# A change to a kernel

A Trainium2 kernel in Tile. Each change is traced through the code before it is run; then its result is given, and at the end why.

## The inputs

From the reference program:

~~~python
D_MODEL = 1024
BATCH = 1
SEQ = 1024
DEPTH = 2
N_HEADS = 16
N_KV_HEADS = 2
HEAD_DIM = 64
GROUP = N_HEADS // N_KV_HEADS
ROT_DIM = HEAD_DIM // 4
ROPE_THETA = 500000.0
WINDOW = 128
BLOCK = 128
CONV_CH = D_MODEL // 2
CONV_WIDTH = 31
D_FF = -(-(8 * D_MODEL) // (3 * 256)) * 256
EPS = 1e-6
Q_W = N_HEADS * HEAD_DIM
KV_W = N_KV_HEADS * HEAD_DIM
IN_W = Q_W + 2 * KV_W + 2 * CONV_CH + 2 * D_MODEL
SPLITS = tuple(int(s) for s in np.cumsum([Q_W, KV_W, KV_W, CONV_CH, CONV_CH, D_MODEL])[:])
kernel_name = "hybrid_swa_sink_conformer_gated"
_drawn_inputs = setup_inputs
def setup_inputs(seed: int = 0) -> dict:
    key = jax.random.key(seed)
    ks = jax.random.split(key, 16)
    f32 = jnp.float32
    def nrm(k, shape, scale):
        return jax.random.normal(k, shape, f32) * scale
    return {
        "x": nrm(ks[0], (BATCH, SEQ, D_MODEL), 1.0),
        "norm_mix": 1.0 + nrm(ks[1], (DEPTH, D_MODEL), 0.02),
        "w_in": nrm(ks[2], (DEPTH, D_MODEL, IN_W), D_MODEL ** -0.5),
        "q_norm": 1.0 + nrm(ks[3], (DEPTH, HEAD_DIM), 0.02),
        "k_norm": 1.0 + nrm(ks[4], (DEPTH, HEAD_DIM), 0.02),
        "sinks": nrm(ks[5], (DEPTH, N_HEADS), 0.5),
        "conv_w": nrm(ks[6], (DEPTH, CONV_WIDTH, CONV_CH), CONV_WIDTH ** -0.5),
        "conv_b": nrm(ks[7], (DEPTH, CONV_CH), 0.02),
        "conv_ln_g": 1.0 + nrm(ks[8], (DEPTH, CONV_CH), 0.02),
        "conv_ln_b": nrm(ks[9], (DEPTH, CONV_CH), 0.02),
        "w_conv_out": nrm(ks[10], (DEPTH, CONV_CH, D_MODEL), CONV_CH ** -0.5),
        "w_out": nrm(ks[11], (DEPTH, D_MODEL, D_MODEL), D_MODEL ** -0.5),
        "norm_ffn": 1.0 + nrm(ks[12], (DEPTH, D_MODEL), 0.02),
        "w_gate_up": nrm(ks[13], (DEPTH, D_MODEL, 2 * D_FF), D_MODEL ** -0.5),
        "w_down": nrm(ks[14], (DEPTH, D_FF, D_MODEL), D_FF ** -0.5),
    }
def setup_inputs(seed=0):
    import zlib
    import numpy as np
    out = dict(_drawn_inputs(seed))
    spreads = {}
    factors = {'norm_mix': 4.544,
     'q_norm': 8.0,
     'k_norm': 8.0,
     'sinks': 28.707,
     'conv_b': 3.132,
     'conv_ln_g': 5.149,
     'conv_ln_b': 5.727,
     'norm_ffn': 2.893}
    for name, (base, spread) in spreads.items():
        noise = np.random.default_rng([zlib.crc32(name.encode()), seed]).standard_normal(out[name].shape)
        drawn = base * np.exp(spread * noise) if base else spread * noise
        out[name] = __import__('jax').numpy.asarray(drawn.astype(out[name].dtype))
    for name, factor in factors.items():
        out[name] = (out[name] * factor).astype(out[name].dtype)
    return out
~~~

## The kernel

This version passes the check below. Parts that the changes do not touch are left out, as marked.

~~~python
import heapq
import itertools
from contextlib import ExitStack
import numpy as np
import concourse.bass as bass
import concourse.tile as tile
from concourse import mybir
from concourse.masks import make_identity
from concourse._compat import with_exitstack
F32 = mybir.dt.float32
F32R = mybir.dt.float32r
U32 = mybir.dt.uint32
AF = mybir.ActivationFunctionType
ALU = mybir.AluOpType
AX = mybir.AxisListType
PSUM = bass.MemoryType.PSUM
DRAM = bass.MemoryType.DRAM
P = 128
T = 1024
D = 1024
DEPTH = 2
KD = D // P
NB = T // P
HD = 64
NH = 16
CC = 4
CW = 31
DFF = 2816
NF = DFF // P
EPS = 1e-6
NEG = -1.0e30
HALF = 512
V_GM = 0
V_GF = 8
V_GQ = 16
V_GK = 17
V_CB = 18
V_LG = 22
V_LB = 26
V_CWT = 30
V_SK = V_CWT + CC * CW
NV = V_SK + NH
W_Q, W_K, W_V, W_U, W_UG, W_GA, W_GB = 0, 8, 9, 10, 14, 18, 26
@with_exitstack
def trunk(ctx, tc, xT, win, wcv, wout, wgu, wdn, vecs, cosT, sinT, outT):
    nc = tc.nc
    def pool(name, bufs=1, space=None, stack=None, side=None):
        kw = dict(name=name, bufs=bufs, reuse_waits="tile")
        if side is not None:
            kw["side"] = side
        if space is not None:
            kw["space"] = space
        if space is DRAM:
            kw.pop("reuse_waits")
        return (stack or ctx).enter_context(tc.tile_pool(**kw))
    cst = pool("cst")
    tp = pool("t")
    sm = pool("sm", 2)
    dp = pool("dp", 1, DRAM)
    hlp = wp = psm = None
    order = ctx.enter_context(tc.manual_schedule(engines=MAN))
    ident = cst.tile([P, P], F32, name="ident")
    make_identity(nc, ident)
    onesD = cst.tile([P, 1], F32, name="onesD")
    nc.gpsimd.memset(onesD, 1.0 / D)
    onesC = cst.tile([P, 1], F32, name="onesC")
    nc.gpsimd.memset(onesC, 1.0 / HALF)
    onesmat = cst.tile([P, P], F32, name="onesmat")
    nc.gpsimd.memset(onesmat, 1.0)
    meanmat = cst.tile([P, P], F32, name="meanmat")
    nc.gpsimd.memset(meanmat, 1.0 / HALF)
    blk1 = cst.tile([P, 2], F32, name="blk1")
# ... lines 73 to 75 left out
    mprev = cst.tile([P, P], F32, name="mprev")
# ... lines 77 to 79 left out
    mneg = cst.tile([P, P], F32, name="mneg")
# ... lines 81 to 83 left out
    mhalf = cst.tile([P, 16], F32, name="mhalf")
    nc.gpsimd.memset(mhalf, -0.5)
    vec = []
    for l in range(DEPTH):
        v = cst.tile([P, NV], F32, name=f"vec{l}")
# ... lines 89 to 103 left out
    def fetch(limit=len(wseq)):
        limit = min(limit, wends[part[0]])
        while given[2] < limit and given[2] <= given[0] + AHEAD + 1:
            src, n = wseq[given[2]]
            raw = wp.tile([P, n], F32, tag="raw", bufs=WRAW, name="raw")
# ... lines 109 to 111 left out
        while given[1] < given[2] and given[1] <= given[0] + AHEAD:
            n = wseq[given[1]][1]
            raw = raws.pop(0)
            wh = wp.tile([P, n], F32R, tag="wh", bufs=WHI, name="wh")
            wl = wp.tile([P, n], F32R, tag="wl", bufs=WLO, name="wl")
# ... lines 117 to 120 left out
    def next_w():
        fetch()
        given[0] += 1
        return ready.pop(0)
    fw = fq = actd = tdn = sdn = None
    pieces = []
    def piece(src, n=HALF, eng=None):
        hi = fw.tile([P, n], F32R, tag="phi", bufs=NPC, name="phi")
        nc.scalar.copy(hi, src)
        lo = fw.tile([P, n], F32R, tag="plo", bufs=NPC, name="plo")
        (eng or nc.gpsimd).tensor_tensor(out=lo, in0=src, in1=hi.bitcast(F32), op=ALU.subtract)
        return hi, lo
    def wraw(src, n=KD * P):
        r = fw.tile([P, n], F32, tag="fraw", bufs=NRAW, name="fraw")
        nc.sync.dma_start(r, src)
        return r
    def fsum():
        return fw.tile([P, HALF], F32, tag="fs", bufs=4, name="fs")
    def stream(l):
# ... lines 140 to 162 left out
        for _, (a, ac), (b, bc) in DOWN:
            for p in range(NG):
                r = fw.tile([P, D], F32, tag="fraw", bufs=NRAW, name="fraw")
# ... lines 166 to 169 left out
    def ahead(n):
        while len(pieces) < n:
            p = next(fstream, None)
            if p is None:
                return
            pieces.append(p)
    def next_p():
        ahead(PAHEAD)
        return pieces.pop(0)
    clock = [0]
    events = []
    serial = itertools.count()
    def at(when, fn):
        heapq.heappush(events, (when, next(serial), fn))
    def after(n, fn):
        at(clock[0] + n, fn)
    busy = set()
    turn = [0]
    def when_free(bank, n, fn):
        def go():
            if bank in busy:
                after(0.25, go)
            else:
                fn()
        after(n, go)
    def tick():
        clock[0] += 1
        while events and events[0][0] <= clock[0]:
            heapq.heappop(events)[2]()
    def flush():
        while events:
            heapq.heappop(events)[2]()
    def mm3(ps, w, wc, x, first, last, ns=(0, 1)):
        wh, wl = w
        xh, xl = x
        for j, (a, b) in enumerate(((wh, xh), (wh, xl), (wl, xh))):
            for n in ns:
                sl = slice(n * HALF, (n + 1) * HALF)
                nc.tensor.matmul(ps[:, sl], a[:, wc], b[:, sl],
                                 start=first and j == 0, stop=last and j == 2)
    def pstile(wide=False):
        turn[0] = (turn[0] + 1) % 3 if wide else 0
        if wide and turn[0] == 2:
            return psm.tile([P, 4, 2 * P], F32, tag="S", bufs=1, name="ps").rearrange("p a b -> p (a b)")
        return psm.tile([P, T], F32, tag="ps", bufs=2, name="ps")
    def ps_pT(name):
        return psm.tile([P, HALF], F32, tag="pT", bufs=1, name=name)
    def ps_o(name):
        return psm.tile([P, HALF], F32, tag="po", bufs=1, name=name)
    def dense(xs, wide=False):
        w = next_w()
        ps = pstile(wide)
        n = len(xs)
        for k in range(n):
            mm3(ps, w, slice(k * P, (k + 1) * P), xs[k], k == 0, k == n - 1)
            if k < n - 1:
                tick()
        return ps
    def t4(name):
        return tp.tile([P, T], F32, tag="t4", bufs=T4, name=name)
    def pair(tag_i):
        h = hlp.tile([P, T], F32R, tag="hl", bufs=16, name=f"h{tag_i}")
        l_ = hlp.tile([P, T], F32R, tag="hl", bufs=16, name=f"l{tag_i}")
        return h, l_
    def split_plain(x, i):
        h, l_ = pair(i)
        nc.scalar.copy(h, x)
        nc.vector.tensor_tensor(out=l_, in0=x, in1=h.bitcast(F32), op=ALU.subtract)
        return h, l_
    def split_g(x, g, i):
        h, l_ = pair(i)
        nc.scalar.activation(h, x, AF.Copy, scale=g)
        nc.vector.scalar_tensor_tensor(out=l_, in0=x, scalar=g, in1=h.bitcast(F32),
                                       op0=ALU.mult, op1=ALU.subtract)
        return h, l_
    def sumsq(acc, x, e, first=False, add=None):
        sq = acc if e == 0 else t4("sq")
        if first:
            nc.gpsimd.tensor_tensor(out=sq, in0=x, in1=x, op=ALU.mult)
        else:
            nc.scalar.activation(sq, x, AF.Square)
        if e > 0:
            (add or nc.gpsimd).tensor_tensor(out=acc, in0=acc, in1=sq, op=ALU.add)
    def tokmean(pss, acc, ones):
        for b in range(NB):
            nc.tensor.matmul(pss[:, b:b + 1], acc[:, b * P:(b + 1) * P], ones, start=True, stop=True)
        return pss[:, 0:NB]
    def rsqrt_eps(pss, out):
        tmp = sm.tile([P, NB], F32, tag="rse", name="rse")
        nc.vector.tensor_scalar(out=tmp, in0=pss, scalar1=1.0, scalar2=EPS, op0=ALU.mult, op1=ALU.add)
        nc.gpsimd.tensor_tensor(out=out, in0=tmp, in1=mhalf[:, 0:NB], op=ALU.pow)
        return tmp
    def diag(r):
        dg = t4("dg")
        nc.vector.tensor_tensor(out=dg.rearrange("p (b c) -> p b c", b=NB),
                                in0=ident.unsqueeze(1).broadcast_to([P, NB, P]),
                                in1=r.unsqueeze(2).broadcast_to([P, NB, P]), op=ALU.mult)
        return dg
    def bcast_half(pb, dg, out, n):
        sl = slice(n * HALF, (n + 1) * HALF)
        nc.tensor.matmul(pb, onesmat, dg[:, sl], start=True, stop=True)
        nc.scalar.copy(out[:, sl], pb)
    xsp = None
    for l in range(DEPTH):
        vl = vec[l]
        def V(c, n=1):
            return vl[:, c:c + n]
# ... lines 277 to 279 left out
        if l == 0:
# ... lines 281 to 283 left out
            wp = pool("w", 1, None, rgt, "right")
            hlp = pool("hl", 1, None, rgt, "right")
            ins = ExitStack()
            ip = pool("ip", 1, None, ins)
            xin = [ip.tile([P, T], F32, name=f"xi{e}") for e in range(KD)]
            with tc.manual_schedule(engines={mybir.EngineType.SP}):
                fetch(1)
                for e in range(KD):
                    nc.sync.dma_start(xin[e], xT[e])
                    if e == 0:
                        fetch(2)
                nc.sync.dma_start(vec[1], vecs[1])
            for e in range(KD):
                x = xin[e]
                xs.append(split_g(x, V(V_GM + e), f"x{e}"))
                sumsq(acc, x, e, True, nc.vector)
            ins.close()
        mix = ExitStack()
        mp = pool("mp", 1, None, mix)
        ct = mp.tile([P, T], F32, name="ct")
        st_ = mp.tile([P, T], F32, name="st_")
        nc.sync.dma_start(ct, cosT)
        nc.sync.dma_start(st_, sinT)
        e64 = mp.tile([P, NB], F32, name="e64")
        R = mp.tile([P, T], F32, name="R")
        lsum = mp.tile([P, T], F32, name="lsum")
        yd = [dp.tile([P, T], F32, name=f"yd{l}_{c}") for c in range(CC)]
        zd = [dp.tile([P, T], F32, name=f"zd{l}_{c}") for c in range(CC)]
        mA = [dp.tile([P, T], F32, name=f"mA{l}_{i}") for i in range(8)]
        sB = [dp.tile([P, T], F32, name=f"sB{l}_{i}") for i in range(8)]
        att = ExitStack()
        ap_ = pool("ap", 1, None, att)
        rot = ap_.tile([P, T], F32, name="rot")
        nc.gpsimd.memset(rot, 0.0)
        def norm_a():
            rtok = sm.tile([P, NB], F32, tag="rtok", name="rtok")
            msx = rsqrt_eps(tokmean(ps_o("pss"), acc, onesD), rtok)
            nc.vector.tensor_scalar(out=e64, in0=msx, scalar1=HD * EPS, scalar2=None, op0=ALU.mult)
            dg = diag(rtok)
            [when_free('pT', 3 + 2 * n, lambda n=n: bcast_half(ps_pT("pb"), dg, R, n)) for n in range(2)]
        def inproj():
            return dense(xs)
        def rope(src):
            for h in range(2):
                o = h * HD
                nc.sync.dma_start(rot[o:o + 8], src[o + 8:o + 16])
                nc.sync.dma_start(rot[o + 8:o + 16], src[o:o + 8])
            nc.gpsimd.tensor_tensor(out=src, in0=src, in1=ct, op=ALU.mult)
            nc.gpsimd.tensor_tensor(out=rot, in0=rot, in1=st_, op=ALU.mult)
        def headnorm(sq, f):
            pss = ps_o("pssh")
            for b in range(NB):
                nc.tensor.matmul(pss[:, 2 * b:2 * b + 2], sq[:, b * P:(b + 1) * P], blk1,
                                 start=True, stop=True)
            ssb = sm.tile([P, NB, 2], F32, tag="ssb", name="ssb")
            nc.vector.tensor_tensor(out=ssb, in0=pss[:, 0:16].rearrange("p (b h) -> p b h", h=2),
                                    in1=e64.unsqueeze(2).broadcast_to([P, NB, 2]), op=ALU.add)
            nc.gpsimd.tensor_tensor(out=f, in0=ssb.rearrange("p b h -> p (b h)"), in1=mhalf, op=ALU.pow)
            return ssb
        def rope_add(src):
            nc.vector.tensor_tensor(out=src, in0=src, in1=rot, op=ALU.add)
        kh = [ap_.tile([P, T], F32R, name=f"kh{h}") for h in range(2)]
        kl = [ap_.tile([P, T], F32R, name=f"kl{h}") for h in range(2)]
        vv = ap_.tile([P, NB, 2, P], F32R, name="vv")
        def keys(ps):
            k32 = t4("k32")
            nc.scalar.activation(k32, ps, AF.Copy, scale=V(V_GK))
            sq = t4("sqh")
            nc.scalar.activation(sq, ps, AF.Square)
            after(1 if l else NA + 0.5, lambda: rope(k32))
            f8 = sm.tile([P, 16], F32, tag="f8", name="f8")
            def norm():
                fk = sm.tile([P, 16], F32, tag="fk", name="fk")
                headnorm(sq, fk)
                nc.vector.tensor_scalar(out=f8, in0=fk, scalar1=8.0, scalar2=None, op0=ALU.mult)
            def turn(g):
                pt = ps_pT("ptk")
                for b in range(4):
                    bb = 4 * g + b
                    nc.tensor.transpose(pt[:, b * P:(b + 1) * P], k32[:, bb * P:(bb + 1) * P], ident)
                kd = t4("kd")
                kdv = kd.rearrange("p (b h) -> p b h", b=8)
                for d in range(2):
                    nc.vector.tensor_tensor(
                        out=kdv[:, :, d * HD:(d + 1) * HD],
                        in0=pt.rearrange("p (b h) -> p b h", b=8),
                        in1=f8[:, 8 * g:8 * g + 8].unsqueeze(2).broadcast_to([P, 8, HD]), op=ALU.mult)
                when_free('po', 3, lambda: back(g, kdv, 0))
                when_free('po', 4, lambda: back(g, kdv, 1))
            def back(g, kdv, h):
                pk = ps_o("pk")
                for b in range(4):
                    nc.tensor.transpose(pk[:, b * P:(b + 1) * P], kdv[:, 2 * b + h, :], ident)
                sl = slice(g * HALF, (g + 1) * HALF)
                nc.scalar.copy(kh[h][:, sl], pk)
                nc.vector.tensor_tensor(out=kl[h][:, sl], in0=pk, in1=kh[h][:, sl].bitcast(F32),
                                        op=ALU.subtract)
# ... lines 381 to 387 left out
            def turn(g):
                pt = ps_pT("ptv")
                for b in range(4):
                    bb = 4 * g + b
                    nc.tensor.transpose(pt[:, b * P:(b + 1) * P], v32[:, bb * P:(bb + 1) * P], ident)
                ptv = pt.rearrange("p (b h d) -> p b h d", b=4, h=2)
                vs = vv[:, 4 * g:4 * g + 4]
                for h in range(2):
                    nc.scalar.copy(vs[:, :, h, 0:HD], ptv[:, :, h, :])
                    nc.vector.tensor_tensor(out=vs[:, :, h, HD:P], in0=ptv[:, :, h, :],
                                            in1=vs[:, :, h, 0:HD].bitcast(F32), op=ALU.subtract)
# ... lines 399 to 402 left out
        def conv_u(c, ps):
            ur = t4("ur")
            nc.vector.tensor_tensor(out=ur, in0=ps, in1=R, op=ALU.mult)
            held_u[c] = ur
        def conv_g(c, ps):
            ug = t4("ug")
            nc.vector.tensor_tensor(out=ug, in0=ps, in1=R, op=ALU.mult)
            nc.scalar.activation(ug, ug, AF.Sigmoid)
            a = ap_.tile([P, T + CW - 1], F32, tag="a", bufs=2, name="a")
            nc.gpsimd.memset(a[:, 0:CW - 1], 0.0)
            nc.gpsimd.tensor_tensor(out=a[:, CW - 1:], in0=held_u.pop(c), in1=ug, op=ALU.mult)
            after(6, lambda: avals.update({c: a}))
        def conv_taps():
            for c in range(CC):
# ... lines 417 to 420 left out
                y = ap_.tile([P, T], F32, tag="y", bufs=1, name="y")
# ... lines 422 to 438 left out
        def tap(when):
            if next(taps):
                conv_done[0] += 1
                when += TS
            else:
                when += 0.5
            if conv_done[0] < CC * CW:
                at(when, lambda: tap(when))
            else:
                when_free('pT', LN1, ln_mean)
        def ln_mean():
            ys = {}
            def load(c):
                ys[c] = ap_.tile([P, T], F32, tag="a", bufs=2, name="y")
                nc.sync.dma_start(ys[c], yd[c])
            def mean(n):
                sl = slice(n * HALF, (n + 1) * HALF)
                pb = ps_pT("pmu")
                nc.tensor.matmul(pb, meanmat, lsum[:, sl], start=True, stop=True)
                nc.scalar.copy(lsum[:, sl], pb)
            def center(c):
                y = ys[c]
                nc.vector.tensor_tensor(out=y, in0=y, in1=lsum, op=ALU.subtract)
                sq = s2 if c == 0 else t4("sq")
                nc.scalar.activation(sq, y, AF.Square)
                nc.sync.dma_start(yd[c], y)
                if c > 0:
                    after(2, lambda: nc.vector.tensor_tensor(out=s2, in0=s2, in1=sq, op=ALU.add))
                if c < 2:
                    load(c + 2)
            def var():
                rln = sm.tile([P, NB], F32, tag="rln", name="rln")
                rsqrt_eps(tokmean(ps_o("pssl"), s2, onesC), rln)
                load(0)
                load(1)
                def spread():
                    dg = diag(rln)
                    for n in range(2):
                        when_free('pT', 1.5 + 2 * n, lambda n=n: bcast_half(ps_pT("pb"), dg, lsum, n))
                after(4, spread)
                for c in range(CC):
                    after(10 + LC[c], lambda c=c: out(c))
            def out(c):
                y = ys[c]
                nc.vector.tensor_tensor(out=y, in0=y, in1=lsum, op=ALU.mult)
                nc.scalar.activation(y, y, AF.Silu, bias=V(V_LB + c), scale=V(V_LG + c))
                nc.sync.dma_start(zd[c], y)
                if c < 2:
                    load(c + 2)
            s2 = ap_.tile([P, T], F32, tag="y", bufs=1, name="s2")
            load(0)
            load(1)
            mean(0)
            when_free('pT', 2, lambda: mean(1))
            for c in range(CC):
                after(4 + LC[c], lambda c=c: center(c))
            when_free('po', 4 + LC[3] + 6, var)
        qready = {}
        def queries(i, ps):
            q32 = t4("q32")
            nc.scalar.activation(q32, ps, AF.Copy, scale=V(V_GQ))
            sq = t4("sqh")
            nc.scalar.activation(sq, ps, AF.Square)
            rope(q32)
            fq = sm.tile([P, 16], F32, tag="fq", bufs=3, name="fq")
            nfq = sm.tile([P, 16], F32, tag="nfq", bufs=3, name="nfq")
            sr = sm.tile([P, NB, 2], F32, tag="sr", bufs=3, name="sr")
            qs = [ap_.tile([P, T], F32R, tag="qs", bufs=QSB, name=f"qs{h}") for h in range(2)]
            def norm():
                ssb = headnorm(sq, fq)
                def finish():
                    nc.vector.tensor_scalar(out=nfq, in0=fq, scalar1=-1.0, scalar2=None, op0=ALU.mult)
                    nc.vector.tensor_tensor(out=sr.rearrange("p b h -> p (b h)"),
                                            in0=ssb.rearrange("p b h -> p (b h)"), in1=fq, op=ALU.mult)
                    nc.vector.tensor_tensor(
                        out=sr, in0=sr,
                        in1=V(V_SK + 2 * i, 2).unsqueeze(1).broadcast_to([P, NB, 2]), op=ALU.mult)
                after(5, finish)
            def split():
                rope_add(q32)
                for h in range(2):
                    hi = slice(h * HD, (h + 1) * HD)
                    lo = slice((1 - h) * HD, (2 - h) * HD)
                    nc.scalar.copy(qs[h][hi], q32[hi])
                for h in range(2):
                    hi = slice(h * HD, (h + 1) * HD)
                    lo = slice((1 - h) * HD, (2 - h) * HD)
                    after(1.5 + h, lambda hi=hi, lo=lo, h=h: nc.vector.tensor_tensor(
                        out=qs[h][lo], in0=q32[hi], in1=qs[h][hi].bitcast(F32), op=ALU.subtract))
            when_free('po', QN, norm)
            after(QSP, split)
            at(clock[0] + QSP + 3.2, lambda: qready.update({i: (fq, nfq, sr, qs)}))
        Av = {}
        def unit_s(i, j):
            fq, nfq, sr, qs = qready[i]
            hk = i // 4
            if j == 0:
                Av[i] = ap_.tile([P, T], F32, tag="A", bufs=AB, name="A")
            S = psm.tile([P, 4, 2 * P], F32, tag="S", bufs=1, name="S")
            for n in range(4):
                b, h = 2 * j + n // 2, n % 2
                qb = qs[h][:, b * P:(b + 1) * P]
                c0 = P if b == 0 else 0
                ks = slice(b * P - P + c0, (b + 1) * P)
                nc.tensor.matmul(S[:, n, c0:], qb, kh[hk][:, ks], start=True, stop=False)
                nc.tensor.matmul(S[:, n, c0:], qb, kl[hk][:, ks], start=False, stop=True)
            sc = ap_.tile([P, 4, P + 1], F32, tag="sc", bufs=SCB, name="sc")
            nc.gpsimd.tensor_copy(sc[:, :, P], sr[:, 2 * j:2 * j + 2].rearrange("p b h -> p (b h)"))
            f0 = 2 if j == 0 else 0
            nc.scalar.copy(sc[:, f0:, 0:P], S[:, f0:, P:])
            den = sm.tile([P, 4], F32, tag="den", bufs=3, name="den")
            def top():
                if j == 0:
                    nc.vector.tensor_tensor(out=sc[:, 0:2, 0:P], in0=S[:, 0:2, P:],
                                            in1=mneg.unsqueeze(1).broadcast_to([P, 2, P]), op=ALU.add)
                nc.vector.copy_predicated(
                    sc[:, f0:, 0:P], mprev.bitcast(U32).unsqueeze(1).broadcast_to([P, 4 - f0, P]),
                    S[:, f0:, 0:P])
                mx = sm.tile([P, 4], F32, tag="mx", name="mx")
                nc.vector.tensor_reduce(out=mx, in_=sc, axis=AX.X, op=ALU.max)
                nm = sm.tile([P, 4], F32, tag="nm", name="nm")
                nc.vector.tensor_tensor(out=nm, in0=mx, in1=nfq[:, 4 * j:4 * j + 4], op=ALU.mult)
                for n in range(4):
                    nc.scalar.activation(sc[:, n], sc[:, n], AF.Exp, bias=nm[:, n:n + 1],
                                         scale=fq[:, 4 * j + n:4 * j + n + 1], accum_out=den[:, n:n + 1])
            def norm():
                ri = sm.tile([P, 4], F32, tag="ri", name="ri")
                nc.vector.reciprocal(ri, den)
                for n in range(4):
                    nc.scalar.activation(sc[:, n, 0:P], sc[:, n, 0:P], AF.Copy, scale=ri[:, n:n + 1])
            after(T1, top)
            after(T2, norm)
            when_free('pT', TD, lambda: unit_t(i, j, sc))
        def unit_t(i, j, sc):
            busy.add('pT')
            pt = ps_pT("pT").rearrange("p (n q) -> p n q", n=4)
            for n in range(4):
                nc.tensor.transpose(pt[:, n], sc[:, n, 0:P], ident)
            ph = ap_.tile([P, 4, P], F32R, tag="ph", bufs=1, name="ph")
            nc.scalar.copy(ph, pt)
            pl = ap_.tile([P, 4, P], F32R, tag="pl", bufs=1, name="pl")
            after(0.6, lambda: masks(i, j, pt, ph, pl))
        def masks(i, j, pt, ph, pl):
            nc.vector.tensor_tensor(out=pl, in0=pt, in1=ph.bitcast(F32), op=ALU.subtract)
            busy.remove('pT')
            own = []
            for k, src in enumerate((ph, pl)):
                mo = ap_.tile([P, 4, P], F32R, tag=f"mo{k}", bufs=1, name="mo")
                nc.gpsimd.affine_select(out=mo, in_=src.bitcast(F32), pattern=[[0, 4], [1, P]],
                                        compare_op=ALU.is_ge, fill=0.0, base=0, channel_multiplier=-1)
                own.append(mo)
                nc.gpsimd.affine_select(out=src, in_=src.bitcast(F32), pattern=[[0, 4], [-1, P]],
                                        compare_op=ALU.is_gt, fill=0.0, base=0, channel_multiplier=1)
            when_free('po', AD - 0.6, lambda: unit_o(i, j, own, (ph, pl)))
        def unit_o(i, j, own, prv):
            hk = i // 4
            A = Av[i]
# ... lines 596 to 607 left out
            sh = sm.tile([P, 2, P], F32, tag="sh", bufs=1, name="sh")
# ... lines 609 to 611 left out
            def add():
                for h in range(2):
                    hs = slice(h * HD, (h + 1) * HD)
                    nc.vector.tensor_tensor(out=av[hs], in0=pov[hs, :, h, :], in1=sh[hs], op=ALU.add)
                busy.remove('po')
                done_o.add((i, j))
            after(1.2, add)
        gheld = {}
        def gate(ps):
            g = t4("g")
            nc.vector.tensor_tensor(out=g, in0=ps, in1=R, op=ALU.mult)
            nc.scalar.activation(g, g, AF.Sigmoid)
            return g
        done_o = set()
        def mul_a(i):
            if (i, 3) not in done_o:
                after(1, lambda: mul_a(i))
                return
            g = gheld.pop(i)
            nc.gpsimd.tensor_tensor(out=g, in0=g, in1=Av.pop(i), op=ALU.mult)
            nc.sync.dma_start(mA[i], g)
        wk, wv = next_w(), next_w()
        psk = pstile()
        psv = psm.tile([P, 4, 2 * P], F32, tag="S", bufs=1, name="psv").rearrange("p a b -> p (a b)")
# ... lines 636 to 650 left out
        def project(j):
            ps = inproj()
            if j < W_K:
                queries(j, ps)
            elif W_U <= j < W_UG:
                conv_u(j - W_U, ps)
            elif W_UG <= j < W_GA:
                conv_g(j - W_UG, ps)
            elif W_GA <= j < W_GB:
                gheld[j - W_GA] = gate(ps)
                mul_a(j - W_GA)
            else:
                nc.sync.dma_start(sB[j - W_GB], gate(ps))
        for idx, j in enumerate(INPROJ[2:-TAIL]):
            if idx == 0:
                after(NV_, lambda: values(psv))
            project(j)
            if idx == 1:
                tap(clock[0] + 2)
            if idx == 2:
                start = clock[0] + S0
                for n in range(32):
                    at(start + SP * n, lambda n=n: unit_s(n // 4, n % 4))
# ... lines 674 to 682 left out
        for c in range(CC):
            z = zp.tile([P, T], F32, tag="z", bufs=4, name="z")
            nc.sync.dma_start(z, zd[c])
            zh = zp.tile([P, T], F32R, name=f"zh{c}")
            nc.scalar.copy(zh, z)
            zl = zp.tile([P, T], F32R, name=f"zl{c}")
            nc.vector.tensor_tensor(out=zl, in0=z, in1=zh.bitcast(F32), op=ALU.subtract)
            zs.append((zh, zl))
        for j in INPROJ[-TAIL:]:
            project(j)
            tick()
        ms = []
        for i in range(8):
            ga = zp.tile([P, T], F32, tag="ga", bufs=3, name="ga")
            nc.sync.dma_start(ga, mA[i])
            gb = zp.tile([P, T], F32, tag="gb", bufs=3, name="gb")
# ... lines 699 to 710 left out
        xacc = [xp.tile([P, T], F32, name=f"xa{e}") for e in range(KD)]
        xsp = [dp.tile([P, T], F32, name=f"xs{l}_{e}") for e in range(KD)]
        actd = [dp.tile([P, T], F32, name=f"act{l}_{f}") for f in range(NF)]
        tdn = [dp.tile([P, T], F32, name=f"td{l}_{f}") for f in range(NF)]
        sdn = [dp.tile([P, D], F32, name=f"sd{l}_{f}") for f in range(NF)]
# ... lines 716 to 728 left out
        def bank(name="b"):
            return fps.tile([P, HALF], F32, tag="b", bufs=8, name=name)
        def prod(ps, a, ai, bh, bl, first, last):
            ah, al = a
            for j, (w, x) in enumerate(((ah, bh), (ah, bl), (al, bh))):
                nc.tensor.matmul(ps, w[:, ai * P:(ai + 1) * P], x, start=first and j == 0,
                                 stop=last and j == 2, skip_group_check=True)
        def prod4(ps, a, b, first, last):
            for k in range(4):
                prod(ps, a, k, b[0][:, k], b[1][:, k], first and k == 0, last and k == 3)
        bp = pool("bp", 1, None, rgt, "right")
        B = {}
        for n in ("11", "21", "22"):
            B[n] = [bp.tile([P, 4, HALF], F32R, name=f"B{n}{w}") for w in "hl"]
# ... lines 743 to 745 left out
        B["12"] = [b12p.tile([P, 4, HALF], F32R, name=f"B12{w}") for w in "hl"]
# ... lines 747 to 759 left out
        R = fp.tile([P, T], F32, name="R")
        def fnorm():
            rtok = sm.tile([P, NB], F32, tag="rtok", name="rtok")
            rsqrt_eps(tokmean(bank("pss"), acc, onesD), rtok)
            dg = diag(rtok)
            for n in range(2):
                after(4 + 2 * n, lambda n=n: bcast_half(bank("pb"), dg, R, n))
# ... lines 767 to 788 left out
        def subs(*ops):
            for o, x, y in ops:
                nc.vector.tensor_tensor(out=o, in0=x, in1=y, op=ALU.subtract)
        def finish(f, g, u, sl=slice(0, T)):
            nc.scalar.activation(g[:, sl], g[:, sl], AF.Silu)
            nc.gpsimd.tensor_tensor(out=g[:, sl], in0=g[:, sl], in1=u[:, sl], op=ALU.mult)
            if sl.stop < T:
                return
            nc.sync.dma_start(actd[f], g)
            if f < NG:
                first.append(g)
                return
            a, b = first.pop(), g
            def late():
                subs((b[:, h1], b[:, h1], a[:, h0]), (b[:, h0], b[:, h1], b[:, h0]))
                nc.sync.dma_start(tdn[f - NG], a)
                nc.sync.dma_start(tdn[f], b)
            after(3, lambda: subs((a[:, h0], a[:, h1], a[:, h0]), (a[:, h1], b[:, h1], a[:, h1])))
            after(4, late)
        def block_sums(p, when):
            lo, up = (fq.tile([P, D], F32, tag=f"dw{k}", bufs=1, name="dw") for k in range(2))
            nc.sync.dma_start(lo, wdn[l, p])
            nc.sync.dma_start(up, wdn[l, p + NG])
            def last():
                subs((up[:, h0], up[:, h0], lo[:, h0]))
                nc.sync.dma_start(sdn[p], lo)
                nc.sync.dma_start(sdn[p + NG], up)
            after(when[0], lambda: nc.vector.tensor_tensor(out=up[:, h1], in0=lo[:, h1], in1=up[:, h1], op=ALU.add))
            after(when[1], lambda: subs((lo[:, h1], lo[:, h0], lo[:, h1])))
            after(when[2], lambda: subs((lo[:, h0], up[:, h1], lo[:, h0])))
            after(when[3], last)
        h0, h1 = slice(0, HALF), slice(HALF, T)
        for n in ("t1", "t2", "t3", "t4"):
            B[n] = [btp.tile([P, 4, HALF], F32R, name=f"B{n}{w}") for w in "hl"]
# ... lines 823 to 843 left out
        fq = pool("fq", 1, None, fst)
        def half(name):
            return fq.tile([P, HALF], F32, tag="c", bufs=4, name=name)
        dve = ExitStack()
        dve.enter_context(tc.manual_schedule(engines={mybir.EngineType.DVE}))
        add = lambda o, x, y, op=ALU.add: nc.vector.tensor_tensor(out=o, in0=x, in1=y, op=op)
# ... lines 850 to 894 left out
        dst = ExitStack()
# ... lines 896 to 898 left out
        if not last:
            wp = pool("w", 1, None, rgt, "right")
            hlp = pool("hl", 1, None, rgt, "right")
            xnx = [dp.tile([P, T], F32, name=f"xn{e}") for e in range(KD)]
# ... lines 903 to 906 left out
        us = [da.tile([P, HALF], F32, name=f"us{e}") for e in range(4)]
        u3 = [da.tile([P, HALF], F32, name=f"u3{e}") for e in range(4)]
        begun = set()
        def half_of(e, n):
            x = da.tile([P, HALF], F32, tag="x", bufs=6, name="x")
            nc.sync.dma_start(x, xsp[e][:, hv[n]])
            return x
# ... lines 914 to 955 left out
        for n, (name, _, _) in enumerate(DOWN):
# ... lines 957 to 978 left out
NG = NF // 2
FORD = [f for p in range(NG) for f in (p, p + NG)]
DOWN = [("p1", (0, (0, 0)), (0, (0, 0))), ("p6", (1, (0, 0)), (1, (1, 1))), ("p2", (0, (1, 0)), (0, (1, 0))),
        ("p7", (1, (0, 1)), (1, (0, 1))), ("p5", (1, (1, 1)), (1, (0, 0))), ("p4", (0, (1, 1)), (1, (1, 0))),
        ("p3", (1, (1, 0)), (0, (1, 1)))]
HALVES = {"p2": (0, 0), "p5": (4, 1), "p4": (4, 0), "p3": (0, 1)}
NCL = 2
NPC = 7
PAHEAD = 5
NRAW = 4
FL = 3
_u = [W_U + c for c in range(CC)]
_ug = [W_UG + c for c in range(CC)]
_ga = [W_GA + i for i in range(8)]
_gb = [W_GB + i for i in range(8)]
INPROJ = [W_K, W_V, _u[0], _ug[0], 0, _u[1], _ug[1], 1, _gb[0], _u[2], 2, _ug[2], _ga[0], 3, _gb[1], _ga[1],
          4, _u[3], _ga[2], 5, _ug[3], _ga[3], 6, _gb[2], _ga[4], 7, _gb[3], _ga[5], _gb[4], _gb[5],
          _ga[6], _ga[7], _gb[6], _gb[7]]
_E = mybir.EngineType
MAN = {_E.PE}
AB = 2
AHEAD = 1
TD, AD = 7.5, 5.5
S0 = 16
SP = 6.0
TAIL = 2
T1, T2, SCB = 2.2, 3.5, 2
QSP = 7
TS = 1.42
LN1 = 7
LC = (0, 2, 7, 9)
NA = 2
NV_ = 7
FN = 6
QN = 5
QSB = 4
WRAW, WHI, WLO, T4 = 2, 3, 2, 4
def _tables():
    inv = (500000.0 ** (-np.arange(0, 16, 2) / 16)).astype(np.float32)
    ang = np.arange(T, dtype=np.float32)[:, None] * inv[None, :]
    c = np.cos(ang.astype(np.float64)).astype(np.float32).T
    s = np.sin(ang.astype(np.float64)).astype(np.float32).T
    ct = np.ones((P, T), np.float32)
    st = np.zeros((P, T), np.float32)
    for o in (0, HD):
        ct[o:o + 8] = c
        ct[o + 8:o + 16] = c
        st[o:o + 8] = -s
        st[o + 8:o + 16] = s
    return ct, st
def _tiles(w, k, n):
    L = w.shape[0]
    return np.ascontiguousarray(
        w.reshape(L, k, P, n, P).transpose(0, 3, 2, 1, 4).reshape(L, n, P, k * P))
def _layout(i):
    i = {k: np.asarray(v) for k, v in i.items()}
    vecs = np.zeros((DEPTH, P, NV), np.float32)
    for l in range(DEPTH):
        v = vecs[l]
        v[:, V_GM:V_GM + 8] = i["norm_mix"][l].reshape(8, P).T
        v[:, V_GF:V_GF + 8] = i["norm_ffn"][l].reshape(8, P).T
        v[:, V_GQ] = np.tile(i["q_norm"][l], 2)
        v[:, V_GK] = np.tile(i["k_norm"][l], 2)
        v[:, V_CB:V_CB + CC] = i["conv_b"][l].reshape(CC, P).T
        v[:, V_LG:V_LG + CC] = i["conv_ln_g"][l].reshape(CC, P).T
        v[:, V_LB:V_LB + CC] = i["conv_ln_b"][l].reshape(CC, P).T
        v[:, V_CWT:V_CWT + CC * CW] = i["conv_w"][l].reshape(CW, CC, P).transpose(2, 1, 0).reshape(P, CC * CW)
        v[:, V_SK:V_SK + NH] = np.broadcast_to(i["sinks"][l][None, :], (P, NH))
    ct, st = _tables()
    return dict(
        xT=np.ascontiguousarray(i["x"][0].T).reshape(KD, P, T),
        win=_tiles(i["w_in"], KD, 34),
        wcv=_tiles(i["w_conv_out"], CC, 8),
        wout=_tiles(i["w_out"], KD, 8),
        wgu=_tiles(i["w_gate_up"], KD, 2 * NF),
        wdn=np.ascontiguousarray(i["w_down"]).reshape(DEPTH, NF, P, D),
        vecs=vecs, cosT=ct, sinT=st,
    )
def kernel(**inputs):
    import concourse.bacc as _bacc
    from concourse.bass_utils import run_bass_kernel_spmd as _run
    nc = _bacc.Bacc("TRN2", target_bir_lowering=False, num_devices=1)
    arrays = _layout(inputs)
    args = {}
    for name, a in arrays.items():
        args[name] = nc.dram_tensor(name, a.shape, F32, kind="ExternalInput").ap()
    args["outT"] = nc.dram_tensor("outT", (KD, P, T), F32, kind="ExternalOutput").ap()
    with tile.TileContext(nc, schedule_with_timeline_sim=True) as tc:
        trunk(tc, **args)
    r = _run(nc, [arrays], core_ids=[0])
    return np.ascontiguousarray(r.results[0]["outT"].reshape(D, T).T).reshape(1, T, D)
~~~

## The check

Each version is built for the chip and then run in the instruction-level simulator with its race detector on. The run must end, and the outputs must be finite and agree with the reference within bounds. A version can fail by a data race, a semaphore race, a deadlock, NaN or inf, wrong values, a read of memory that it has not written, or a refusal by the build. The simulator fills memory that was never written with NaN and refuses most reads of bytes that still belong to an earlier tile. Tile gives a tile its slot at its first write; tiles of one tag take their slots in the order in which the code first writes them, while other ready work may be reordered; a deadlock over slots is found when the kernel is built.

## Change 1, to the kernel above

~~~diff
--- before.py
+++ after.py
@@ -33,16 +33,17 @@
 V_GM = 0
 V_GF = 8
 V_GQ = 16
-V_GK = 17
-V_CB = 18
-V_LG = 22
-V_LB = 26
-V_CWT = 30
+V_GK = 20
+V_CB = 21
+V_LG = 25
+V_LB = 29
+V_CWT = 33
 V_SK = V_CWT + CC * CW
-NV = V_SK + NH
+V_IN = V_SK + NH
+NV = V_IN + 4 * 8
 W_Q, W_K, W_V, W_U, W_UG, W_GA, W_GB = 0, 8, 9, 10, 14, 18, 26
 @with_exitstack
-def trunk(ctx, tc, xT, win, wcv, wout, wgu, wdn, vecs, cosT, sinT, outT):
+def trunk(ctx, tc, xT, win, wcv, wout, wgu, wdn, vecs, cosT, sinT, cosQ, sinQ, outT):
     nc = tc.nc
     def pool(name, bufs=1, space=None, stack=None, side=None):
         kw = dict(name=name, bufs=bufs, reuse_waits="tile")
@@ -300,10 +301,6 @@
             ins.close()
         mix = ExitStack()
         mp = pool("mp", 1, None, mix)
-        ct = mp.tile([P, T], F32, name="ct")
-        st_ = mp.tile([P, T], F32, name="st_")
-        nc.sync.dma_start(ct, cosT)
-        nc.sync.dma_start(st_, sinT)
         e64 = mp.tile([P, NB], F32, name="e64")
         R = mp.tile([P, T], F32, name="R")
         lsum = mp.tile([P, T], F32, name="lsum")
@@ -311,6 +308,8 @@
         zd = [dp.tile([P, T], F32, name=f"zd{l}_{c}") for c in range(CC)]
         mA = [dp.tile([P, T], F32, name=f"mA{l}_{i}") for i in range(8)]
         sB = [dp.tile([P, T], F32, name=f"sB{l}_{i}") for i in range(8)]
+        qr = [dp.tile([2, 2, 8, 8, T], F32, name=f"qr{l}_{g}") for g in range(2)]
+        qn = [dp.tile([2, 3 * P, T], F32, name=f"qn{l}_{g}") for g in range(2)]
         att = ExitStack()
         ap_ = pool("ap", 1, None, att)
         rot = ap_.tile([P, T], F32, name="rot")
@@ -323,23 +322,22 @@
             [when_free('pT', 3 + 2 * n, lambda n=n: bcast_half(ps_pT("pb"), dg, R, n)) for n in range(2)]
         def inproj():
             return dense(xs)
-        def rope(src):
-            for h in range(2):
-                o = h * HD
-                nc.sync.dma_start(rot[o:o + 8], src[o + 8:o + 16])
-                nc.sync.dma_start(rot[o + 8:o + 16], src[o:o + 8])
-            nc.gpsimd.tensor_tensor(out=src, in0=src, in1=ct, op=ALU.mult)
-            nc.gpsimd.tensor_tensor(out=rot, in0=rot, in1=st_, op=ALU.mult)
-        def headnorm(sq, f):
+        def tables(cos, sin):
+            ts = [ap_.tile([P, T], F32, tag="A", bufs=AB, name=n) for n in ("ct", "st_")]
+            nc.sync.dma_start(ts[0], cos)
+            nc.sync.dma_start(ts[1], sin)
+            return ts
+        def rope(src, swaps, ts):
+            for o, i, n in swaps:
+                nc.sync.dma_start(rot[o:o + n], src[i:i + n])
+            nc.gpsimd.tensor_tensor(out=src, in0=src, in1=ts[0], op=ALU.mult)
+            nc.gpsimd.tensor_tensor(out=rot, in0=rot, in1=ts[1], op=ALU.mult)
+        def headnorm(sq, ones, n):
             pss = ps_o("pssh")
             for b in range(NB):
-                nc.tensor.matmul(pss[:, 2 * b:2 * b + 2], sq[:, b * P:(b + 1) * P], blk1,
+                nc.tensor.matmul(pss[:, n * b:n * b + n], sq[:, b * P:(b + 1) * P], ones,
                                  start=True, stop=True)
-            ssb = sm.tile([P, NB, 2], F32, tag="ssb", name="ssb")
-            nc.vector.tensor_tensor(out=ssb, in0=pss[:, 0:16].rearrange("p (b h) -> p b h", h=2),
-                                    in1=e64.unsqueeze(2).broadcast_to([P, NB, 2]), op=ALU.add)
-            nc.gpsimd.tensor_tensor(out=f, in0=ssb.rearrange("p b h -> p (b h)"), in1=mhalf, op=ALU.pow)
-            return ssb
+            return pss[:, 0:n * NB].rearrange("p (b h) -> p b h", h=n)
         def rope_add(src):
             nc.vector.tensor_tensor(out=src, in0=src, in1=rot, op=ALU.add)
         kh = [ap_.tile([P, T], F32R, name=f"kh{h}") for h in range(2)]
@@ -350,11 +348,16 @@
             nc.scalar.activation(k32, ps, AF.Copy, scale=V(V_GK))
             sq = t4("sqh")
             nc.scalar.activation(sq, ps, AF.Square)
-            after(1 if l else NA + 0.5, lambda: rope(k32))
+            ts = tables(cosT, sinT)
+            swaps = [(h * HD + a, h * HD + b, 8) for h in range(2) for a, b in ((0, 8), (8, 0))]
+            after(1 if l else NA + 0.5, lambda: rope(k32, swaps, ts))
             f8 = sm.tile([P, 16], F32, tag="f8", name="f8")
             def norm():
                 fk = sm.tile([P, 16], F32, tag="fk", name="fk")
-                headnorm(sq, fk)
+                ssb = sm.tile([P, NB, 2], F32, tag="ssb", name="ssb")
+                nc.vector.tensor_tensor(out=ssb, in0=headnorm(sq, blk1, 2),
+                                        in1=e64.unsqueeze(2).broadcast_to([P, NB, 2]), op=ALU.add)
+                nc.gpsimd.tensor_tensor(out=fk, in0=ssb.rearrange("p b h -> p (b h)"), in1=mhalf, op=ALU.pow)
                 nc.vector.tensor_scalar(out=f8, in0=fk, scalar1=8.0, scalar2=None, op0=ALU.mult)
             def turn(g):
                 pt = ps_pT("ptk")
@@ -494,40 +497,73 @@
                 after(4 + LC[c], lambda c=c: center(c))
             when_free('po', 4 + LC[3] + 6, var)
         qready = {}
-        def queries(i, ps):
-            q32 = t4("q32")
-            nc.scalar.activation(q32, ps, AF.Copy, scale=V(V_GQ))
+        ssq = {}
+        qtab = []
+        start = [None]
+        def queries(t, ps):
+            g, m = t // 4, t % 4
+            gain = V(V_GQ + m)
+            if t == 0:
+                qtab.extend(tables(cosQ, sinQ))
             sq = t4("sqh")
-            nc.scalar.activation(sq, ps, AF.Square)
-            rope(q32)
+            hi, lo = (ap_.tile([P, T], F32R, tag=f"q{w}", bufs=1, name=f"q{w}") for w in "hl")
+            def store():
+                for w, x in enumerate((hi, lo)):
+                    dst = qn[g][w, (m - 1) * P:m * P] if m else qr[g][w].rearrange("s h r t -> (s h r) t")
+                    nc.sync.dma_start(dst, x.bitcast(F32))
+            if m:
+                nc.scalar.activation(hi, ps, AF.Copy, scale=gain)
+                nc.scalar.activation(sq, ps, AF.Square)
+                nc.vector.scalar_tensor_tensor(out=lo, in0=ps, scalar=gain, in1=hi.bitcast(F32),
+                                               op0=ALU.mult, op1=ALU.subtract)
+                store()
+            else:
+                q32 = t4("q32")
+                nc.scalar.activation(q32, ps, AF.Copy, scale=gain)
+                nc.scalar.activation(sq, ps, AF.Square)
+                rope(q32, [(0, HD, HD), (HD, 0, HD)], qtab)
+                def split():
+                    rope_add(q32)
+                    nc.scalar.copy(hi, q32)
+                    after(1.5, low)
+                def low():
+                    nc.vector.tensor_tensor(out=lo, in0=q32, in1=hi.bitcast(F32), op=ALU.subtract)
+                    store()
+                after(QSP, split)
+            def norm():
+                pss = headnorm(sq, V(V_IN + 8 * m, 8), 8)
+                if m == 0:
+                    ssq[g] = sm.tile([P, NB, 8], F32, tag="ssq", bufs=2, name="ssq")
+                    base = e64.unsqueeze(2).broadcast_to([P, NB, 8])
+                else:
+                    base = ssq[g]
+                nc.vector.tensor_tensor(out=ssq[g], in0=pss, in1=base, op=ALU.add)
+                for i in ((), (0,), (1,), (2, 3))[m]:
+                    at(max(clock[0] + 1, start[0] + 4 * SP * (4 * g + i - 1)), lambda i=i: factors(g, i))
+            when_free('po', QN, norm)
+        def factors(g, p):
+            i = 4 * g + p
             fq = sm.tile([P, 16], F32, tag="fq", bufs=3, name="fq")
             nfq = sm.tile([P, 16], F32, tag="nfq", bufs=3, name="nfq")
             sr = sm.tile([P, NB, 2], F32, tag="sr", bufs=3, name="sr")
+            own = ssq[g][:, :, 2 * p:2 * p + 2]
+            fv = fq.rearrange("p (b h) -> p b h", h=2)
+            nc.gpsimd.tensor_tensor(out=fv, in0=own, in1=mhalf.rearrange("p (b h) -> p b h", h=2), op=ALU.pow)
             qs = [ap_.tile([P, T], F32R, tag="qs", bufs=QSB, name=f"qs{h}") for h in range(2)]
-            def norm():
-                ssb = headnorm(sq, fq)
-                def finish():
-                    nc.vector.tensor_scalar(out=nfq, in0=fq, scalar1=-1.0, scalar2=None, op0=ALU.mult)
-                    nc.vector.tensor_tensor(out=sr.rearrange("p b h -> p (b h)"),
-                                            in0=ssb.rearrange("p b h -> p (b h)"), in1=fq, op=ALU.mult)
-                    nc.vector.tensor_tensor(
-                        out=sr, in0=sr,
-                        in1=V(V_SK + 2 * i, 2).unsqueeze(1).broadcast_to([P, NB, 2]), op=ALU.mult)
-                after(5, finish)
-            def split():
-                rope_add(q32)
-                for h in range(2):
-                    hi = slice(h * HD, (h + 1) * HD)
-                    lo = slice((1 - h) * HD, (2 - h) * HD)
-                    nc.scalar.copy(qs[h][hi], q32[hi])
-                for h in range(2):
-                    hi = slice(h * HD, (h + 1) * HD)
-                    lo = slice((1 - h) * HD, (2 - h) * HD)
-                    after(1.5 + h, lambda hi=hi, lo=lo, h=h: nc.vector.tensor_tensor(
-                        out=qs[h][lo], in0=q32[hi], in1=qs[h][hi].bitcast(F32), op=ALU.subtract))
-            when_free('po', QN, norm)
-            after(QSP, split)
-            at(clock[0] + QSP + 3.2, lambda: qready.update({i: (fq, nfq, sr, qs)}))
+            for h in range(2):
+                hh = 2 * p + h
+                for w in range(2):
+                    q = qs[h].bitcast(F32)
+                    nc.sync.dma_start(q[w * HD:w * HD + 16], qr[g][w, :, hh])
+                    nc.sync.dma_start(q[w * HD + 16:(w + 1) * HD], qn[g][w, hh * 48:(hh + 1) * 48])
+            def finish():
+                nc.vector.tensor_scalar(out=nfq, in0=fq, scalar1=-1.0, scalar2=None, op0=ALU.mult)
+                nc.vector.tensor_tensor(out=sr, in0=own, in1=fv, op=ALU.mult)
+                nc.vector.tensor_tensor(
+                    out=sr, in0=sr,
+                    in1=V(V_SK + 2 * i, 2).unsqueeze(1).broadcast_to([P, NB, 2]), op=ALU.mult)
+            after(4, finish)
+            at(clock[0] + 5, lambda: qready.update({i: (fq, nfq, sr, qs)}))
         Av = {}
         def unit_s(i, j):
             fq, nfq, sr, qs = qready[i]
@@ -667,10 +703,10 @@
             project(j)
             if idx == 1:
                 tap(clock[0] + 2)
-            if idx == 2:
-                start = clock[0] + S0
+            if j == W_Q + 1:
+                start[0] = clock[0] + S0
                 for n in range(32):
-                    at(start + SP * n, lambda n=n: unit_s(n // 4, n % 4))
+                    at(start[0] + SP * n, lambda n=n: unit_s(n // 4, n % 4))
             tick()
         while events:
             tick()
@@ -991,16 +1027,16 @@
 _ug = [W_UG + c for c in range(CC)]
 _ga = [W_GA + i for i in range(8)]
 _gb = [W_GB + i for i in range(8)]
-INPROJ = [W_K, W_V, _u[0], _ug[0], 0, _u[1], _ug[1], 1, _gb[0], _u[2], 2, _ug[2], _ga[0], 3, _gb[1], _ga[1],
-          4, _u[3], _ga[2], 5, _ug[3], _ga[3], 6, _gb[2], _ga[4], 7, _gb[3], _ga[5], _gb[4], _gb[5],
+INPROJ = [W_K, W_V, _u[0], _ug[0], 0, 4, 1, _u[1], _ug[1], 2, _gb[0], 3, _u[2], _ug[2], _ga[0], 5, _ga[1],
+          _u[3], _ug[3], 6, _ga[2], 7, _gb[1], _ga[3], _gb[2], _ga[4], _gb[3], _gb[4], _ga[5], _gb[5],
           _ga[6], _ga[7], _gb[6], _gb[7]]
 _E = mybir.EngineType
 MAN = {_E.PE}
 AB = 2
 AHEAD = 1
 TD, AD = 7.5, 5.5
-S0 = 16
-SP = 6.0
+S0 = 13
+SP = 5.6
 TAIL = 2
 T1, T2, SCB = 2.2, 3.5, 2
 QSP = 7
@@ -1025,7 +1061,16 @@
         ct[o + 8:o + 16] = c
         st[o:o + 8] = -s
         st[o + 8:o + 16] = s
-    return ct, st
+    cq, sq = np.tile(c, (16, 1)), np.tile(s, (16, 1))
+    sq[:HD] *= -1
+    return ct, st, cq, sq
+def _query_rows():
+    r = np.arange(NH * HD).reshape(2, 8, HD)
+    out = []
+    for g in range(2):
+        out.append(r[g][:, :16].reshape(8, 2, 8).transpose(1, 0, 2).ravel())
+        out.append(r[g][:, 16:].ravel())
+    return np.concatenate(out)
 def _tiles(w, k, n):
     L = w.shape[0]
     return np.ascontiguousarray(
@@ -1033,26 +1078,31 @@
 def _layout(i):
     i = {k: np.asarray(v) for k, v in i.items()}
     vecs = np.zeros((DEPTH, P, NV), np.float32)
+    rows = _query_rows()
     for l in range(DEPTH):
         v = vecs[l]
         v[:, V_GM:V_GM + 8] = i["norm_mix"][l].reshape(8, P).T
         v[:, V_GF:V_GF + 8] = i["norm_ffn"][l].reshape(8, P).T
-        v[:, V_GQ] = np.tile(i["q_norm"][l], 2)
+        for m in range(4):
+            v[:, V_GQ + m] = i["q_norm"][l][rows[m * P:(m + 1) * P] % HD]
+            v[:, V_IN + 8 * m:V_IN + 8 * m + 8] = rows[m * P:(m + 1) * P, None] // HD == np.arange(8)
         v[:, V_GK] = np.tile(i["k_norm"][l], 2)
         v[:, V_CB:V_CB + CC] = i["conv_b"][l].reshape(CC, P).T
         v[:, V_LG:V_LG + CC] = i["conv_ln_g"][l].reshape(CC, P).T
         v[:, V_LB:V_LB + CC] = i["conv_ln_b"][l].reshape(CC, P).T
         v[:, V_CWT:V_CWT + CC * CW] = i["conv_w"][l].reshape(CW, CC, P).transpose(2, 1, 0).reshape(P, CC * CW)
         v[:, V_SK:V_SK + NH] = np.broadcast_to(i["sinks"][l][None, :], (P, NH))
-    ct, st = _tables()
+    ct, st, cq, sq = _tables()
+    win = i["w_in"].copy()
+    win[:, :, :NH * HD] = win[:, :, rows]
     return dict(
         xT=np.ascontiguousarray(i["x"][0].T).reshape(KD, P, T),
-        win=_tiles(i["w_in"], KD, 34),
+        win=_tiles(win, KD, 34),
         wcv=_tiles(i["w_conv_out"], CC, 8),
         wout=_tiles(i["w_out"], KD, 8),
         wgu=_tiles(i["w_gate_up"], KD, 2 * NF),
         wdn=np.ascontiguousarray(i["w_down"]).reshape(DEPTH, NF, P, D),
-        vecs=vecs, cosT=ct, sinT=st,
+        vecs=vecs, cosT=ct, sinT=st, cosQ=cq, sinQ=sq,
     )
 def kernel(**inputs):
     import concourse.bacc as _bacc
~~~

### Trace

1. The diff in order.
 - `V_GQ` widens to 4 columns (16 to 19), later offsets move by 3, and `V_IN` adds 32; `NV` goes from 170 to 205.
 - `trunk` gains `cosQ`, `sinQ`. `ct` and `st_` leave pool `mp`.
 - DRAM tiles `qr` [2,2,8,8,T] and `qn` [2,384,T] are added, two of each per layer.
 - `tables` draws two tiles of tag `A` (bufs 2). `rope` takes a swap list. `headnorm` returns a PSUM view of tag `po`.
 - `keys` builds its own `ssb` and uses `tables(cosT, sinT)`.
 - `queries` writes `hi`, `lo` (tags `qh`, `ql`, bufs=1), stores them, and accumulates `ssq`. `factors` loads `qs` by DMA.
 - The start of the units moves to `j == W_Q + 1`; `INPROJ`, `S0` and `SP` change.
 - The host adds query tables, a row permutation, gains and indicator columns.

2. Host permutation. For g=0, `r[g][:, :16].reshape(8, 2, 8).transpose(1, 0, 2)` gives 128 rows ordered (s, h, r). Then 8*48 = 384 rows hold dims 16..63 by head. That makes four tiles per g, so tile t has g=t//4, m=t%4. Head hh lies in `qn` rows 48hh to 48hh+47. Pair 0 uses rows 0..95 (m=1), pair 1 rows 96..191 (m=1,2), pair 2 rows 192..287 (m=2,3), pair 3 rows 288..383 (m=3). The tuple `((), (0,), (1,), (2, 3))[m]` releases each pair after its last tile. Gains use `rows % HD` and indicators `rows // HD`; both repeat for g=1, since 512 rows are 8 whole heads. Columns: `V_CWT` = 33, `V_SK` = 157, `V_IN` = 173, end 205. These agree.

3. Rope signs. `cosQ` row s*64+h*8+r is cos of frequency r. `sq[:HD] *= -1` negates s=0. `swaps` exchanges partitions 0..63 and 64..127, pairing dim r with r+8. First half: x1 cos − x2 sin; second: x2 cos + x1 sin. Correct. `rot` is fully overwritten by the two 64-row DMAs, so nothing from the key rope stays.

4. Does `rot` get overwritten before its addition? Let c be the clock at `queries(0)`. `xs` has 8 entries, so `dense` ticks 7 times, and the loop ends with one `tick()`. `INPROJ[2:]` begins u0, ug0, 0, 4, 1, so `queries(4)` runs at c+8 and `queries(1)` at c+16. `split` of tile 0 is due at c+QSP = c+7 and is emitted in that tick, ahead of `rope` of tile 4 at c+8. The addition precedes the overwrite in code, so Tile's dependency tracking orders them. The key's `rope_add` call is in left-out lines; tile 0 keeps its old position in the projection order.

5. Tag `A`. The key tables take both slots; the query tables are written at c, after the key's `rope` (due at most 2.5 ticks after it was scheduled). Their last readers are in `rope` of tile 4 at c+8. `Av[0]` comes from `unit_s(0, 0)` at c+16+13. Every reader of an old tile stands before the next tile's first write, so this tag drains.

6. `headnorm` with n=8: 8 blocks of 8 columns make 64 fp32 columns, inside one bank. The add into `ssq[g]` has one PSUM input on VectorE. For m>0 it updates `ssq[g]` in place; pair 0's columns only gain zeros from later tiles. `factors` runs `pow` on gpsimd with SBUF operands only, as an engine without PSUM access needs. The [P,8,2] views match.

7. `qs` contents. `qs[h]` gets hi in partitions 0..63 and lo in 64..127, for both h. `kd` duplicates each key head into both 64-row halves, so the placement of hi and lo is free. The store casts nothing, because both sides are F32 views. The source `qr[g][w, :, hh]` is [2,8,T] against [16,T], with equal counts and matching order; whether the builder takes the different ranks, and whether it takes F32R operands filled by a DMA, no printed line settles.

8. Tags `qh` and `ql`, one slot each: can two tiles interleave their first writes? For m=0, `hi` is written in `split` at +7 by `nc.scalar.copy(hi, q32)`, and `lo` only in `low`, 1.5 later. For m>0, both are written at once inside `queries`.
 - Tile 0: `split` at c+7; `low` due c+8.5, emitted in tick c+9. `queries(4)` at c+8 writes neither. Clean.
 - Tile 4 (m=0): `split` due c+15, emitted in that tick of the `dense` of projection 1. `low` is due c+16.5, so tick c+17.
 - Tile 1 (m=1): `queries(1)` at c+16 emits `nc.scalar.activation(hi, ps, AF.Copy, scale=gain)`, then `nc.vector.scalar_tensor_tensor(out=lo, ...)`, then `store()`.
 First writes in code order: `qh` is hi(0), hi(4), hi(1); `ql` is lo(0), lo(1), lo(4). The two tags disagree about tiles 4 and 1.

9. Follow the slots.
 - hi(1) needs the sole `qh` slot from hi(4), whose release depends on all its accessors. These include `low` of tile 4, reading `in1=hi.bitcast(F32)`, and the store after it.
 - `low` of tile 4 makes the first write of lo(4), which takes the sole `ql` slot only after lo(1), written first in code, has been given it and released.
 - lo(1) reads hi(1) as `in1=hi.bitcast(F32)`, so it needs hi(1) written.
 - hi(1) waits on hi(4) again.
 The chain hi(1) → low(4) → lo(1) → hi(1) is closed.

10. Could reordering open it? ScalarE is outside `MAN`, so its ready work may move, but lo(1) is never ready without hi(1), and lo(4) may not be first written ahead of lo(1) in tag `ql`. Could an off-by-one in the clock remove it? `low` would have to fire by tick c+16; its due time is c+15+1.5 and clocks are whole, so it fires at c+17. `queries(1)` runs after the seventh tick of its `dense`, exactly c+16. `fetch` and `next_w` in printed form do not tick. The interleaving stands in layer 0.

11. Remaining places. Later projections alternate only m>0 tiles (2, 3, 5, 6, 7), which write both halves together, so no second crossing occurs within the layer. Space: 8 KiB leaves `mp` and 8 KiB enters `ap_`, with a few hundred bytes in `sm` and `cst`; growth is small.

12. Weighing. The arithmetic, permutation, tables and `A` reuse hold. The rank mismatch and the F32R load stay open as weaker risks of a refusal. The crossed first writes of `qh` and `ql` between tiles 4 and 1 follow on every schedule allowed by the tag order, and are met when slots are assigned. The forecast is a deadlock found at the build.

Verdict before the run: it deadlocks (chance of passing: 6 in 100).

### Result

The version deadlocked.

~~~text
DeadlockException: Deadlock detected!
Tile a_1774 (needed by I-1775, InstMemset from kernel.py::415) is waiting for a slot of tag 'a' (without tag= or offset=, a tile's tag is its name) of pool 'ap' (bufs=2); all of that tag's slots are held by a_1004, a_574.
Tile qs0_1591 (needed by I-1593, InstDMACopy from kernel.py::557) is waiting for a slot of tag 'qs' of pool 'ap' (bufs=4); all of that tag's slots are held by qs0_1251, qs0_882, qs1_1252, qs1_883.
Tile qh_817 (needed by I-819, InstActivation from kernel.py::515) is waiting for a slot of tag 'qh' (without tag= or offset=, a tile's tag is its name) of pool 'ap' (bufs=1); all of that tag's slots are held by qh_731.
Tile wl_918 (needed by I-920, InstTensorTensor from kernel.py::119) is waiting for a slot of tag 'wl' (without tag= or offset=, a tile's tag is its name) of pool 'w' (bufs=2); all of that tag's slots are held by wl_746, wl_831.
Tile raw_1014 (needed by I-1015, InstDMACopy from kernel.py::110) is waiting for a slot of tag 'raw' (without tag= or offset=, a tile's tag is its name) of pool 'w' (bufs=2); all of that tag's slots are held by raw_828, raw_915.
Tile wh_1016 (needed by I-1018, InstTensorCopy from kernel.py::118) is waiting for a slot of tag 'wh' (without tag= or offset=, a tile's tag is its name) of pool 'w' (bufs=3); all of that tag's slots are held by wh_745, wh_830, wh_917.
If the tiles on a line above must be live at the same time, raise bufs= for their tag or give some of them another tag.
  line 1116, in kernel: with tile.TileContext(nc, schedule_with_timeline_sim=True) as tc:
~~~

## Trying a fix

Steps 8 and 9 of the trace found this fault. The message's `qh_817`, wanted by activation I-819, matches tile 1's `hi`; its holder `qh_731` matches tile 4's. The repair must emit tile 4's `low` before `queries(1)`.

~~~diff
--- before.py
+++ after.py
@@ -526,5 +526,5 @@
                     rope_add(q32)
                     nc.scalar.copy(hi, q32)
-                    after(1.5, low)
+                    after(1, low)
                 def low():
                     nc.vector.tensor_tensor(out=lo, in0=q32, in1=hi.bitcast(F32), op=ALU.subtract)
~~~

Tile 4's `split` runs at c+15, so `low` now runs in tick c+16, inside `dense` and before `queries(1)`. Both tags then order their tiles 0, 4, 1. No slot or byte is added, and later query tiles write both halves together. The held `a`, `qs`, `wl`, `raw` and `wh` slots are probably followers of the stall. A second `t4` or PSUM cycle, or a refusal of the `qr` rank mismatch, could still show; success is likelier. Chance of passing: 77 in 100.

The patched version passed the check.

The run confirms that emitting `low` one tick earlier clears the deadlock, with nothing stalled behind it; the `qr` views and the DMA-filled `qs` passed too. It times nothing, and the patched version was not run on a chip. The patch cures the fault and keeps the whole change. It takes half a tick off the delay asked for between `split` and `low`; since the clock is whole, `low` goes from two ticks after `split` to one. It still hangs on `QSP` and `INPROJ`. The try's "must" is too strong: for this crossing it is enough by the slot rule that `qh` and `ql` order tiles 4 and 1 alike, which emitting tile 4's `hi` and `lo` both after tile 1's would do too, though that was not run. No other printed pair crosses.

## Why change 1 failed

The deciding rule is the check's statement that tiles of one tag are first written in the order in which the code writes them. It applies to `qh` and `ql` separately, and with `bufs=1` each tag must release one tile before it can place the next.

Before the change no second tag was involved. A query tile's halves shared `qs` tiles, and `split` made the first writes of both tiles at once. The delayed subtraction only filled the other 64 partitions of a tile already placed.

On a chip. The build stops while the instructions are being ordered, so no program exists and nothing reaches a chip.

The trace in hindsight. The forecast was right. Steps 8 and 9 decided it and hold on recount.

Step 7 left two doubts open: the [2,8,T] source against a [16,T] destination, and `qs` filled by DMA through an F32 view. The patched version keeps those loads and passed, so the build and the simulator accept both. Step 4 leaned on left-out lines for the key's `rope_add`, and step 5 on when the key's rope is scheduled. The patched version leaves both as they are. No second fault showed.

To carry over. When two tags with few slots hold paired tiles and one path writes the pair at once while another emits the second write later, list the first writes of each tag in code order by clock. If the orders differ and the second tile is computed from the first, the build can deadlock once the slots run out.
